# A change to a kernel

A Trainium2 kernel in raw Bass. Each change is traced through the code before it is run; then its result is given, and at the end why.

## The inputs

From the reference program:

~~~python
D_MODEL = 1024
BATCH = 1
SEQ = 512
DEPTH = 2
N_MIXERS = 2
PLE_DIM = 256
CONV_DIM = D_MODEL
CONV_WIDTH = 31
HEAD_DIM = 64
HEADS_PER_GROUP = 8
DILATION_GROUPS = ((128, 1), (512, 4), (2048, 16))
N_GROUPS = len(DILATION_GROUPS)
QKV_DIM = N_GROUPS * HEADS_PER_GROUP * HEAD_DIM
ATTN_OUT_DIM = HEADS_PER_GROUP * HEAD_DIM
BLOCK = 128
ROPE_THETA = 500000.0
ROT_DIM = HEAD_DIM // 4
EPS = 1e-6
NEG_INF = -1e30
N_CONV_LAYERS = (DEPTH + 1) // 2
N_ATTN_LAYERS = DEPTH // 2
OUT_SCALE = (2.0 * DEPTH) ** -0.5
PLE_SCALE = 0.5
DEPTH_2 = 1
CHUNK = 64
ATT_HEADS = 8
ATT_KV_HEADS = 2
ATT_HEAD_DIM = 64
IDX_HEADS = 8
IDX_HEAD_DIM = 64
TOPK_MAX = 256
Q_BLOCK = 128
MLSTM_HEADS = 4
MLSTM_QK_DIM = 64
MLSTM_V_DIM = 128
CONV_WIDTH_2 = 4
MIX_A = ATT_HEADS * ATT_HEAD_DIM
MIX_B = MLSTM_HEADS * MLSTM_V_DIM
D_FF = 2816
D_IN = sum(SPLIT_WIDTHS)
_drawn_inputs = setup_inputs
def setup_inputs(seed=0):
    out = dict(first_inputs(seed))
    for name, value in second_inputs(seed + 1).items():
        if name != "x":
            out[name + "_2"] = value
    return out
def setup_inputs(seed=0):
    import zlib
    import numpy as np
    out = dict(_drawn_inputs(seed))
    spreads = {}
    factors = {'norm_g': 7.191,
     'conv_dw_b': 5.406,
     'conv_ln_g': 8.0,
     'conv_ln_b': 8.0,
     'attn_q_norm': 8.0,
     'attn_k_norm': 8.0,
     'ple_norm_g': 33.731,
     'ffn1_norm_2': 5.276,
     'mix_norm_2': 3.849,
     'q_norm_2': 94.389,
     'k_norm_2': 92.637,
     'idx_k_norm_2': 112.232,
     'conv_b_2': 28.871,
     'b_i_2': 200.0,
     'b_f_2': 39.472,
     'm_head_norm_2': 64.0,
     'ffn2_norm_2': 23.702}
    for name, (base, spread) in spreads.items():
        noise = np.random.default_rng([zlib.crc32(name.encode()), seed]).standard_normal(out[name].shape)
        drawn = base * np.exp(spread * noise) if base else spread * noise
        out[name] = __import__('jax').numpy.asarray(drawn.astype(out[name].dtype))
    for name, factor in factors.items():
        out[name] = (out[name] * factor).astype(out[name].dtype)
    return out
~~~

## The kernel

This version passes the check below. Parts that the changes do not touch are left out, as marked.

~~~python
from collections import defaultdict
from contextlib import ExitStack, contextmanager
import numpy as np
import concourse.bass as bass
from concourse import mybir
P = 128
S = 512
D = 1024
KC = D // P
RING = 4
AHEAD = 3
EPS = 1e-6
NEG = -1e30
TAKEN = -3e38
CONV_W = 31
D_FF = 2816
FF = D_FF // P
HEAD = 64
# ... lines 19 to 37 left out
NPARAM = _at
LINE = 128
PARAM_ROW = -(-NPARAM // LINE) * LINE
CONSTS = {"ones": 0, "ident": 128, "head_ones": 256, "diag_block": 384, "diag_causal": 512}
NCONST = 640
N_TILES = 26 + 3 + 8 + 8 + 40 + 4 + 8 + (2 * FF + 24) + 40 + 8 + 8 + (2 * FF + 24)
# ... lines 44 to 50 stand in the diff
PI = 3.1415925
ROUND = 1.5 * 2.0 ** 23
TURN = (6.28125, 0.0019350051879882812, 3.019916e-07)
NEAR_TAPS = 3
PLE_AT = (2, 3, 4, 5)
PE_TAPS = [tuple(range(2, 2 + NEAR_TAPS))] * (KC - 1) + [tuple(range(2, 2 + KC))]
# ... lines 57 to 59 left out
CONV_DONE = {e: n + 1 for n, e in enumerate(CONV_ORDER)}
# ... lines 61 to 64 left out
    def at(self, sem, off=0):
        v = self.n.get(sem, 0) + off
        if self.i is not None and self.rate.get(sem, 0):
            if v <= 0 and not isinstance(sem, str):
                raise ValueError(f"a wait in a loop against {v}: {sem.name}")
            return self.i * self.rate[sem] + v
        return v
    def up(self, sem, by=1):
        self.n[sem] = self.n.get(sem, 0) + by
        return self.at(sem)
    @contextmanager
    def repeat(self, eng, times, rates):
        before = dict(self.n)
# ... lines 78 to 89 left out
GATE_TILE = 6
V_TILES = (7, 8, 9)
# ... lines 92 to 115 left out
def build(nc, weights, x_in, ple_in, pos_in, params_in, consts_in, masks_in, out, spill):
    ctx = ExitStack()
    with ctx:
# ... lines 119 to 123 left out
        X = sb("X", [P, KC, S])
# ... lines 125 to 133 left out
        w_hi = sb("w_hi", [P, RING, D], F32R)
        w_lo = sb("w_lo", [P, RING, D])
# ... lines 136 to 142 left out
        rx = sb("rx", [P, S])
        ps = ctx.enter_context(nc.psum_tensor("ps", [P, 8, S], F32))
# ... lines 145 to 170 left out
        mid_hi, mid_lo = scope(("mid_hi", [P, FF, S], F32R), ("mid_lo", [P, FF, S], F32R))
        m_hi, m_lo = scope(("m_hi", [P, KC, S], F32R), ("m_lo", [P, KC, S], F32R))
        with ExitStack() as s_mix:
# ... lines 174 to 180 left out
            with ExitStack() as s_ml:
                ml_U, ml_k, ml_m, ml_h, ml_EB, ml_cT = [s_ml.enter_context(nc.sbuf_tensor(n, sh, F32)) for n, sh in (
# ... lines 183 to 189 left out
        landed = [sem(f"landed{i}") for i in range(RING)]
# ... lines 191 to 193 left out
        stored, spilled, restored, x_kept, x_back = (sem(n) for n in (
            "stored", "spilled", "restored", "x_kept", "x_back"))
        hi_done = sem("hi_done")
        lo_landed = [sem(f"lo_landed{i}") for i in range(RING)]
        tile_done = sem("tile_done")
        read_out = sem("read_out")
# ... lines 200 to 339 left out
        def bank_of(tile):
            return (tile + 3) % 4
        def value_rows(c, g):
            return sq[:, 1, :] if g == 1 else tmp[:, 1, :]
        def slot_bank(j):
            return 7 * (j % 2)
# ... lines 346 to 357 left out
        def _(sp):
            for q in (2, 3):
                sp.dma_start(X[:, 2 * q:2 * q + 2, :], x_in[:, 2 * q:2 * q + 2, :]).then_inc(x_loaded[q], 16)
            for u in range(RING):
                sp.dma_start(w_raw[:, u, :], weights[u]).then_inc(landed[u], 16)
            sp.wait_ge(lo_landed[1], 16)
            for q in range(2):
                sp.dma_start(pl_raw[:, 2 * q:2 * q + 2, :], ple_in[q]).then_inc(ple_loaded, 16)
            sp.dma_start(par[:, PARAMS["w_mq"]:NPARAM], params_in[:, PARAMS["w_mq"]:NPARAM]).then_inc(late_loaded, 16)
            n_tiles = sum(TILES)
            with sp.Fori(1, n_tiles // RING) as i:
                for u in range(RING):
                    sp.wait_ge(lo_landed[u], 16 * i)
                    sp.dma_start(w_raw[:, u, :], weights[RING * i + u]).then_inc(landed[u], 16)
# ... lines 372 to 381 stand in the diff
                u = n % RING
                pool.wait_ge(hi_done, n + 1)
                pool.dma_start(w_lo[:, u, :], w_raw[:, u, :], accum_op=ALU.add).then_inc(lo_landed[u], 16)
            pool.dma_start(con[:, P:NCONST], consts_in[:, P:NCONST]).then_inc(con_loaded, 16)
            first = TILES0[4] + AHEAD + 1
            def y_low(c):
                pool.wait_ge(y_hi, c + 1)
                pool.dma_start(cv_yl[:, c % 2, PAD:PAD + S], cv_a[:, c % 2, :], accum_op=ALU.add).then_inc(y_lo, 16)
            def channel_sum(c):
# ... lines 391 to 393 left out
                else:
                    pool.wait_ge(sum_landed, 16 * c)
                    pool.dma_start(at_C[:, :], cv_Y[:, c, :], accum_op=ALU.add).then_inc(sum_landed, 16)
            def ple_low(m):
                pool.wait_ge(ple_hi, m + 1)
                pool.dma_start(pl_lo[:, m, :], pl_raw[:, m, :], accum_op=ALU.add).then_inc(ple_lo, 16)
            for n in range(RING):
                low(n)
            for c in range(KC):
                y_low(c)
                for n in range(3 if c < KC - 1 else 2):
                    low(RING + 3 * c + n)
# ... lines 406 to 409 left out
            for n in range(RING + 3 * KC - 1, first):
                low(n)
            pool.wait_ge(dve_out, PAIR_CLEARED)
            for c in range(4):
                for j in range(SLOTS):
                    if j in QK_TILES:
# ... lines 416 to 418 left out
                        pool.wait_ge(read_out, READ0[4] + SLOTS * c + j + 1)
# ... lines 420 to 429 left out
        def _(act):
# ... lines 431 to 437 left out
            def prep_hi():
# ... lines 439 to 441 left out
                if n >= RING:
                    act.wait_ge(tile_done, k.at("prep", 1 - RING))
                return copy(w_hi[:, s, :], w_raw[:, s, :])
            def prep_low():
                s = k.n.get("prep", 0) % RING
                act.activation(w_lo[:, s, :].bitcast(F32R), w_raw[:, s, :], ACT.Copy, scale=-1.0).then_inc(hi_done, 1)
# ... lines 448 to 461 left out
            def guess(bank, scale, made=None, times=1):
# ... lines 463 to 466 left out
                act.activation(r0[:, :], ps[:, bank, :], ACT.Ln, bias=col("eps"), scale=scale).then_inc(ln_done, 1)
                act.wait_ge(ln_done, k.up(ln_done))
                act.activation(r0[:, :], r0[:, :], ACT.Exp, scale=-0.5).then_inc(r0_done, 1)
                k.up(r0_done)
            def guess_var():
                act.wait_ge(var_done, k.up(var_done))
                link(act.activation(r0[:, :], var[:, :], ACT.Ln))
                act.activation(r0[:, :], r0[:, :], ACT.Exp, scale=-0.5).then_inc(r0_done, 1)
                k.up(r0_done)
            def square_x(m, n=1):
# ... lines 477 to 480 left out
                act.activation(out_t, X[:, m:m + n, :], ACT.Square).then_inc(x_squared, 1)
                k.up(x_squared)
                k.up(x_summed)
            def new_x(m, n, hi, gain, made, order=None):
                act.wait_ge(made, k.up(made))
                if hi is not None:
                    for j in range(m, m + n):
# ... lines 488 to 490 left out
                        act.activation(dst, src, ACT.Copy, scale=col(gain, j)).then_inc(split_hi, 1)
# ... lines 492 to 514 left out
            def adds_to_x(parts, hi, gain, squared=True, between=None, keep=False, ahead=0):
                for u in range(KC):
                    for _ in range(parts if u < KC - ahead else 0):
                        prep()
                    if between is not None:
                        between(u)
                    if squared:
                        new_x(u, 1, hi, gain, read_out)
                    if keep:
                        act.dma_start(spill[:, u:u + 1, :], X[:, u:u + 1, :]).then_inc(x_kept, 16)
            def ffn_up():
                logs()
                guess(4, 1.0 / D)
                with k.repeat(act, FF // 2, {scaled: 2, tmp_done: 2, gated: 2, split_hi: 2, **prep_rates(4)}) as i:
                    for j in range(2):
# ... lines 530 to 535 left out
                        copy(chunk(mid_hi, 2 * i + j), tmp[:, j:j + 1, :]).then_inc(split_hi, 1)
                        k.up(split_hi)
            for q in (0, 1):
                act.dma_start(X[:, 2 * q:2 * q + 2, :], x_in[:, 2 * q:2 * q + 2, :]).then_inc(x_loaded[q], 16)
# ... lines 540 to 543 left out
            act.activation(sq[:, :, :], X[:, 4:6, :], ACT.Square).then_inc(first_squared, 1)
            act.wait_ge(x_loaded[3], 16)
            for j in range(2):
                act.activation(tmp[:, j, :], X[:, 6 + j, :], ACT.Square).then_inc(first_squared, 1)
# ... lines 548 to 562 left out
            def conv_gate(c):
                act.wait_ge(tile_done, CONV_DONE["s", c])
# ... lines 565 to 575 left out
            for c in range(KC):
# ... lines 577 to 580 left out
                for n, t in enumerate(DVE_TAPS[c][0:2]):
                    act.activation(acc[:, n, t:S], cv_a[:, c % 2, 0:S - t], ACT.Copy if n else ACT.Identity,
                                   bias=0.0 if n else col("taps", 32 * c + CONV_W),
                                   scale=col("taps", 32 * c + CONV_W - 1 - t)).then_inc(taps_begun, 1)
# ... lines 585 to 601 left out
                act.wait_ge(tile_done, CONV_DONE["g", c])
# ... lines 603 to 609 left out
            def projected(t):
                act.wait_ge(tile_done, k.up(tile_done) if t else TILES0[1])
# ... lines 612 to 688 left out
            for c in range(4):
                a = c - 1
                for j in range(SLOTS):
# ... lines 692 to 698 left out
                    if j == GATE_TILE + 1:
                        act.wait_ge(read_out, k.at(read_out))
                        act.activation(at_SG[:, c % 2, :], at_SG[:, c % 2, :], ACT.Silu).then_inc(gated, 1)
# ... lines 702 to 719 left out
                    if j in QK_TILES:
                        if j == 0 and c:
                            act.wait_ge(read_out, k.at(read_out, -1))
                        act.wait_ge(tile_done, k.at(tile_done))
                        raw = at_raw[:, 6 * (c % 2) + QK_TILES.index(j), :]
                        copy(raw, ps[:, slot_bank(j), :]).then_inc(read_out, 1)
# ... lines 726 to 777 left out
            for t in range(13):
                if t == 2:
                    act.wait_ge(small_turned, 1)
                    act.activation(IW[:, :, 0:8], ps[:, 4, :].rearrange("p (b r) -> p b r", r=P)[:, :, 0:8],
                                   ACT.Copy, scale=(HEAD ** -0.5) * (8 ** -0.5)).then_inc(small_copied, 1)
# ... lines 783 to 809 left out
                if t >= RAW_TILES:
# ... lines 811 to 814 left out
                    act.wait_ge(tile_done, k.up(tile_done))
                    copy(first_out(t), ps[:, bank_of(TILES0[9] + t), :]).then_inc(read_out, 1)
# ... lines 817 to 830 left out
            for s_ in range(15):
# ... lines 832 to 866 left out
                if s_ < len(MIX_TILES):
                    act.wait_ge(tile_done, k.up(tile_done))
# ... lines 869 to 886 left out
            for step in range(SPARSE_PAIRS):
                if step and FILL[step - 1][0] != "pb":
                    kind, n = FILL[step - 1]
                    act.wait_ge(tile_done, TILES0[10] + FILL_NO[step - 1] + 1)
# ... lines 891 to 906 left out
                k.up(tile_done)
# ... lines 908 to 919 left out
            act.dma_start(X[:, 0:4, :], spill[:, 0:4, :]).then_inc(x_back, 16)
# ... lines 921 to 926 left out
            for m in range(4):
# ... lines 928 to 931 left out
                if m == 1:
                    act.dma_start(X[:, 4:8, :], spill[:, 4:8, :]).then_inc(x_back, 16)
            stage_end(act, "act", k, 11)
            begin(k, 12)
            adds_to_x(1, H_hi, "ffn2")
            stage_end(act, "act", k, 12)
            begin(k, 13)
            ffn_up()
            stage_end(act, "act", k, 13)
            begin(k, 14)
            adds_to_x(3, None, None, squared=False)
            stage_end(act, "act", k, 14)
        @block.vector
        def _(dve):
            k = Counts()
            k.up(x_summed)
            def link(instr):
                instr.then_inc(dve_chain, 1)
                dve.wait_ge(dve_chain, k.up(dve_chain))
            def prep():
                k.up("prep")
            def prep_rates(tiles):
                return {"prep": tiles}
            def newton(bank, scale, to, made=None, times=1):
                k.up(x_totalled if made is None else made, times)
                dve.wait_ge(ln_done, k.up(ln_done))
                link(dve.tensor_scalar(var[:, :], ps[:, bank, :], scale, EPS, ALU.mult, ALU.add))
                dve.wait_ge(r0_done, k.up(r0_done))
                refine(to)
            def refine(to):
                link(dve.tensor_tensor(to[:, :], r0[:, :], r0[:, :], ALU.mult))
                link(dve.scalar_tensor_tensor(to[:, :], to[:, :], -0.5, var[:, :], ALU.mult, ALU.mult))
                dve.scalar_tensor_tensor(to[:, :], to[:, :], 1.5, r0[:, :], ALU.add, ALU.mult).then_inc(rs_done, 1)
                dve.wait_ge(rs_done, k.up(rs_done))
            def head_var(bank):
                dve.wait_ge(sq_used, k.up(sq_used))
                dve.scalar_tensor_tensor(var[:, :], ps[:, bank, :], 1.0 / HEAD, ex[:, :], ALU.mult, ALU.add)\
# ... lines 969 to 998 left out
            def split(dst, src, hi):
                dve.wait_ge(split_hi, k.up(split_hi))
                dve.tensor_tensor(dst, src, hi.bitcast(F32), ALU.subtract).then_inc(split_lo, 1)
                k.up(split_lo)
            def normed(gain, hi=H_hi, lo=H_lo, between=()):
                for c in range(KC + 1):
                    if c < KC:
                        if c >= 2:
                            dve.wait_ge(split_lo, k.at(split_lo))
                        dve.scalar_tensor_tensor(tmp[:, c % 2, :], X[:, c, :], col(gain, c), rx[:, :], ALU.mult,
                                                 ALU.mult).then_inc(tmp_done, 1)
                        k.up(tmp_done)
                    if c:
                        split(lo[:, c - 1, :], tmp[:, (c - 1) % 2, :], hi[:, c - 1, :])
                    if c in between:
                        between[c]()
            def ple(pl_P, hi, lo, gain, order=None):
                prep()
                newton(4, 1.0 / D, rx)
                link(dve.memset(var[:, :], 0.0))
                for u in range(KC):
# ... lines 1020 to 1022 left out
                    dve.wait_ge(tile_done, k.up(tile_done))
                    dve.tensor_tensor(tmp[:, v, :], ps[:, bank_of(k.n["prep"] - AHEAD - 1), :], rx[:, :], ALU.mult)\
                        .then_inc(read_out, 1)
                    k.up(read_out)
                    if u:
                        split_x(u - 1, 1, hi, lo, gain, order, summed=u < KC - 1)
                    dve.wait_ge(gated, k.up(gated))
                    link(dve.tensor_tensor(tmp[:, v, :], sq[:, v, :], pl_P[:, u, :], ALU.mult))
# ... lines 1031 to 1037 stand in the diff
                    for _ in range(parts):
                        prep()
                    if u and squared:
# ... lines 1041 to 1047 stand in the diff
                    first = parts == 1 and u < KC - 1
                    if not first:
                        aside(u)
                    dve.wait_ge(tile_done, k.up(tile_done, parts))
                    add_x(u, 1, ps[:, bank:bank + 1, :], scale, read_out)
                    if first:
                        aside(u)
                if squared:
                    split_x(KC - 1, 1, hi, lo, gain)
            def ffn_up():
                newton(4, 1.0 / D, rx)
                with k.repeat(dve, FF // 2, {scaled: 2, read_out: 2, tmp_done: 2, gated: 2, split_hi: 2, split_lo: 2,
                                             tile_done: 4, **prep_rates(4)}) as i:
                    for j in range(2):
                        prep()
                        dve.wait_ge(tile_done, k.up(tile_done))
                        dve.tensor_tensor(sq[:, j, :], ps[:, bank_of(k.n["prep"] - AHEAD - 1), :], rx[:, :],
# ... lines 1065 to 1067 left out
                        dve.wait_ge(tile_done, k.up(tile_done))
                        dve.tensor_tensor(tmp[:, j, :], ps[:, bank_of(k.n["prep"] - AHEAD - 1), :], rx[:, :],
# ... lines 1070 to 1074 left out
                        split(chunk(mid_lo, 2 * i + j), tmp[:, j:j + 1, :], chunk(mid_hi, 2 * i + j))
# ... lines 1076 to 1082 left out
            for q, t in ((0, cv_a), (1, cv_acc)):
# ... lines 1084 to 1086 left out
                dve.tensor_tensor(t[:, 0, :], t[:, 0, :], t[:, 1, :], ALU.add).then_inc(first_summed, 1)
# ... lines 1088 to 1100 left out
            def add_diag(c):
                if c < KC - 1:
                    dve.wait_ge(diag_out, c + 1)
                else:
                    dve.wait_ge(tile_done, CONV_DONE["d", c])
                dve.tensor_tensor(cv_Y[:, c, :], running_sums(c)[:, 0, :], ps[:, 5, :], ALU.add).then_inc(y_done, 1)
                k.up(y_done)
            for c in range(KC):
# ... lines 1109 to 1118 left out
                for n, t in enumerate(DVE_TAPS[c]):
# ... lines 1120 to 1126 left out
                    dve.scalar_tensor_tensor(acc, a[:, 0:S - t], w, acc, ALU.mult, ALU.add).then_inc(dve_chain, 1)
# ... lines 1128 to 1180 left out
            dve.wait_ge(read_out, READ0[2])
# ... lines 1182 to 1206 left out
            def masked_pair(a, n):
# ... lines 1208 to 1210 left out
                for u in pair_units(n):
                    st = at_st[:, u % 4, :]
                    link(dve.tensor_tensor_reduce(
                        out=unit_home(a, u), in0=ps[:, score_bank(a, u), :], in1=at_mask[:, unit_rows(u)[1], :],
                        scale=HEAD ** -0.5, scalar=TAKEN, op0=ALU.add, op1=ALU.max, accum_out=st[:, 0:1]))
# ... lines 1216 to 1222 left out
            def values(c, g, ahead=1):
                dve.wait_ge(read_out, k.at(read_out, ahead - 1))
                dve.wait_ge(tile_done, k.at(tile_done, ahead))
                if g == 2 or g == 0 and c:
                    dve.wait_ge(v_turned, GROUPS * c + (g == 2))
                out, u_t, rows = value_rows(c, g), ps[:, slot_bank(V_TILES[g]), :], rx[:, :]
# ... lines 1229 to 1233 left out
            for c in range(4):
                a = c - 1
                for j in range(SLOTS):
# ... lines 1237 to 1239 left out
                    if pair is not None:
                        masked_pair(*pair)
                    prep()
                    if c == 0 and j == 0:
                        newton(4, 1.0 / D, rx)
# ... lines 1245 to 1250 stand in the diff
                        normal_pair(*pair)
                    if j - 1 in SUM_SLOT:
                        n = SUM_SLOT[j - 1]
                        raw, pair = at_raw[:, 6 * (c % 2) + n, :], at_pair[:, n % 2, :]
                        even, odd = ((at_C[:, :], at_S[:, :]), (at_T[:, 0, :], at_T[:, 1, :]))[n % 2]
                        dve.wait_ge(pair_loaded[n % 2], 64 * (3 * c + n // 2 + 1))
                        dve.tensor_tensor(pair, pair, odd, ALU.mult)
                        link(dve.tensor_tensor(raw, raw, even, ALU.mult))
                        link(dve.tensor_tensor(raw, raw, pair, ALU.add))
                        dve.tensor_tensor(raw, raw, rs[:, :], ALU.mult).then_inc(n_done, 1)
# ... lines 1261 to 1271 stand in the diff
            for n in range(1, PAIRS):
                masked_pair(3, n)
                normal_pair(3, n)
            gate(3)
            attention_over(k, unit=(m_done, e_done, p_done, t_done, o_done), pair=(s_done,))
# ... lines 1277 to 1279 left out
            for m in range(4):
# ... lines 1281 to 1283 left out
                dve.wait_ge(tile_done, k.up(tile_done))
# ... lines 1285 to 1299 left out
            adds_to_x(3, 0.5, H_hi, H_lo, "mix")
            stage_end(dve, "dve", k, 8)
            begin(k, 9)
            def first_raw(t):
                dve.wait_ge(tile_done, TILES0[9] + t + 1)
# ... lines 1305 to 1336 left out
            def masked(u):
# ... lines 1338 to 1343 left out
                link(dve.tensor_tensor_reduce(out=ds_P[:, u % 2, 0:n], in0=ps[:, 4 + u % 2, 0:n], in1=bias,
                                              scale=HEAD ** -0.5, scalar=TAKEN, op0=ALU.add, op1=ALU.max,
# ... lines 1346 to 1355 left out
            for t in range(13):
# ... lines 1357 to 1378 left out
                if t == MH + 1:
# ... lines 1380 to 1383 left out
                    dve.tensor_scalar(ml_g[:, 1, :], ml_g[:, 1, :], par[0:4, PARAMS["b_f"]:PARAMS["b_f"] + 1],
                                      None, ALU.add).then_inc(gates_in, 1)
# ... lines 1386 to 1403 left out
            for s_ in range(15):
                h, phase = divmod(s_, 3)
                if s_ - 1 in HEAD_SUMS:
                    dve.wait_ge(sq_used, k.up(sq_used))
                    dve.tensor_scalar(var[:, :], ps[:, 7, :], 1.0 / (P if HEAD_SUMS[s_ - 1][0] == "h" else HEAD), EPS,
                                      ALU.mult, ALU.add).then_inc(var_done, 1)
# ... lines 1410 to 1438 left out
                if s_ - 1 in HEAD_SUMS:
                    kind, m = HEAD_SUMS[s_ - 1]
                    head_newton()
                    if kind == "c":
                        src, gain = dsa_chunk(m)
# ... lines 1444 to 1458 left out
            def gate(step):
                m = FILL[step][1]
                dve.wait_ge(tile_done, TILES0[10] + FILL_NO[step] + 1)
# ... lines 1462 to 1473 left out
            for step in range(SPARSE_PAIRS):
                first = 2 * step + 2
# ... lines 1476 to 1481 left out
                if step + 1 < SPARSE_PAIRS:
                    normalise(first)
                    normalise(first + 1)
# ... lines 1485 to 1497 left out
            for m in range(4):
                prep()
                dve.wait_ge(gated, k.up(gated))
                dve.wait_ge(tile_done, k.up(tile_done))
# ... lines 1502 to 1504 left out
                dve.tensor_tensor(y, y, g, ALU.add).then_inc(tmp_done, 1)
# ... lines 1506 to 1509 left out
            begin(k, 12)
            dve.wait_ge(x_back, 32)
            adds_to_x(1, 1.0, H_hi, H_lo, "ffn2")
            stage_end(dve, "dve", k, 12)
            begin(k, 13)
# ... lines 1515 to 1521 stand in the diff
            k = Counts()
            k.up(x_summed)
            def tile(groups, arriving=None, room=None, between=None):
                s = k.n.get("tile", 0) % RING
                k.up("tile")
                pe.wait_ge(lo_landed[s], k.up(lo_landed[s], 16))
                for bank, first, last, blocks in groups:
                    if room is not None and bank in room:
                        pe.wait_ge(read_out, room[bank])
                    for n, (b, x_hi, x_lo) in enumerate(blocks):
                        if between is not None:
                            between(n)
                        if arriving is not None:
                            pe.wait_ge(split_lo, arriving[n])
                        wh = w_hi[:, s, b * P:(b + 1) * P]
                        wl = w_lo[:, s, b * P:(b + 1) * P].bitcast(F32R)
                        for q, (w, x) in enumerate(((wh, x_hi), (wh, x_lo), (wl, x_hi))):
                            mm = pe.matmul(ps[:, bank, :], w, x, start=first and n == 0 and q == 0,
                                           stop=last and n == len(blocks) - 1 and q == 2,
                                           skip_group_check=between is not None)
                mm.then_inc(tile_done, 1)
            def two_tiles(banks, hi, lo, arriving, order, first_done=None):
                slots = [(k.n["tile"] + n) % RING for n in range(2)]
                k.up("tile", 2)
                ready = [k.up(lo_landed[s], 16) for s in slots]
                for which, b in order:
                    if b == 0:
                        pe.wait_ge(lo_landed[slots[which]], ready[which])
                    pe.wait_ge(split_lo, arriving[b])
                    wh = w_hi[:, slots[which], b * P:(b + 1) * P]
                    wl = w_lo[:, slots[which], b * P:(b + 1) * P].bitcast(F32R)
                    for q, (w, x) in enumerate(((wh, hi), (wh, lo), (wl, hi))):
                        mm = pe.matmul(ps[:, banks[which], :], w, x[:, b, :], start=b == 0 and q == 0,
                                       stop=b == KC - 1 and q == 2, skip_group_check=True)
                    if b == KC - 1:
                        mm.then_inc(tile_done, 1)
                        if which == 0 and first_done is not None:
                            first_done()
            def first_tiles(arriving, late):
# ... lines 1561 to 1563 left out
                for n in range(KC + late):
                    for s in range(2):
# ... lines 1566 to 1572 left out
                        if n >= late:
                            if n == late:
                                pe.wait_ge(lo_landed[s], 16)
                            b = n - late
                            mm = pe.matmul(ps[:, s, :], w_lo[:, s, b * P:(b + 1) * P].bitcast(F32R), H_hi[:, b, :],
                                           start=False, stop=b == KC - 1, skip_group_check=True)
                            if b == KC - 1:
                                mm.then_inc(tile_done, 1)
            def by_turns():
                return [(which, b) for b in range(KC) for which in range(2)]
            def held_back(late, filling):
                first, second = [(0, b) for b in range(KC)], [(1, b) for b in range(KC)]
# ... lines 1585 to 1587 left out
            def blocks(hi, lo, n=KC, at=0, first=0):
                return [(first + b, hi[:, at + b, :], lo[:, at + b, :]) for b in range(n)]
            def single(hi, lo, arriving=None, least=0, between=None):
                pe.wait_ge(read_out, max(least, k.at(read_out, -3)))
                tile([(bank_of(k.n["tile"]), True, True, blocks(hi, lo))], arriving, between=between)
                k.up(read_out)
            def pair(hi, lo, arriving=None):
                pe.wait_ge(read_out, k.at(read_out, -1))
                for n in range(2):
                    tile([(bank_of(k.n["tile"]), True, True, blocks(hi, lo))], None if n else arriving)
# ... lines 1598 to 1609 left out
            def squared(n=KC):
                k.up(x_squared, n)
                k.up(x_summed, n)
            def ple(hi, lo, late, filling, least=(0,) * KC):
                pe.wait_ge(read_out, max(least[1], k.at(read_out, -2)))
                two_tiles([bank_of(k.n["tile"] + n) for n in range(2)], hi, lo, arrivals(), held_back(late, filling), norm)
                k.up(read_out, 2)
                for u in range(2, KC):
# ... lines 1618 to 1625 stand in the diff
                        made = [k.n[split_lo] - FF + 1 + KC * part + b for b in range(n)]
                        tile([(m % 4, part == 0, part == 2, blocks(mid_hi, mid_lo, n=n, at=KC * part))],
                             None if m else made)
                    k.up(read_out)
            def up():
                for u in range(2):
                    pe.wait_ge(read_out, k.at(read_out, -1))
                    tile([(bank_of(k.n["tile"]), True, True, blocks(H_hi, H_lo))], None if u else arrivals())
                    if u == 0:
                        norm()
                    tile([(bank_of(k.n["tile"]), True, True, blocks(H_hi, H_lo))])
                    k.up(read_out)
                with k.repeat(pe, FF // 2 - 1, {"tile": 4, read_out: 2, **{lo: 16 for lo in lo_landed}}):
                    for u in range(2):
                        pair(H_hi, H_lo)
                k.up(split_lo, FF)
# ... lines 1642 to 1668 left out
            for c in range(KC):
                if c + 1 < KC:
                    a = 2 * ((c + 1) % 2)
                    if c:
                        pe.wait_ge(read_out, READ0[0] + c)
# ... lines 1674 to 1688 left out
                else:
                    pe.wait_ge(diag_made, c + 1)
                    for n, (yh, yl) in enumerate(shifted):
                        for q, (low, y) in enumerate(((0, yh), (0, yl), (1, yh))):
                            mm = pe.matmul(ps[:, 5, :], diag(c, low, n), y, start=n == 0 and q == 0,
                                           stop=n == NEAR_TAPS - 1 and q == 2)
                    mm.then_inc(diag_out, 1)
# ... lines 1696 to 1722 left out
            pe.wait_ge(read_out, READ0[1] + 6)
# ... lines 1724 to 1755 left out
            def pair_scores(a, n):
# ... lines 1757 to 1763 left out
                for g in (1, 2):
                    for b in (3, 2, 1, 0):
                        for u in pair_units(n):
                            mm = far_scores(a, u, g, b)
                mm.then_inc(s_done, 1)
            def two_values(a, first):
# ... lines 1770 to 1773 left out
                pe.wait_ge(pt_done, UNITS * a + first + 2)
                r = unit_rows(first)[1]
                for b in (4, 5, 0, 1, 2, 3):
                    for u in (first, first + 1):
# ... lines 1778 to 1780 left out
                        mm = pe.matmul(ps[rows, 6, r * P + q0:r * P + q1],
# ... lines 1782 to 1784 left out
                        if b == 3:
                            mm.then_inc(o_done, 1)
            def turn_probs(a, u):
                pe.wait_ge(p_done, UNITS * a + u + 1)
                probs = unit_home(a, u)
                for n, b in enumerate((1, 0, 2, 3)):
                    mm = pe.transpose(ps[:, turned_bank(u), n * P:(n + 1) * P], probs[:, b * P:(b + 1) * P], ident)
                mm.then_inc(t_done, 1)
# ... lines 1793 to 1797 left out
            def turn_values(c, g):
# ... lines 1799 to 1803 left out
                for b in range(NQ):
                    v = value_rows(c, g)
                    mm = pe.transpose(ps[:, 1, b * P:(b + 1) * P], v[:, b * P:(b + 1) * P], ident)
                mm.then_inc(v_turned, 1)
            def first_projection(n, pairs):
                s = (k.n["tile"] + n // 2) % RING
                for b in pairs:
                    at = (4 * (n % 2) + b) * P
                    wh, wl = w_hi[:, s, at:at + P], w_lo[:, s, at:at + P].bitcast(F32R)
                    for q, (w, x) in enumerate(((wh, at_Yh), (wh, at_Yl), (wl, at_Yh))):
                        mm = pe.matmul(ps[:, n, :], w, x[:, b, :], start=b == 0 and q == 0, stop=b == 3 and q == 2,
# ... lines 1815 to 1857 left out
            for n in range(2):
                s = (k.n["tile"] + n) % RING
                pe.wait_ge(lo_landed[s], k.n[lo_landed[s]] + 16)
# ... lines 1861 to 1879 left out
            for n in range(4):
                mm = first_projection(n, (3,))
                if n % 2:
                    mm.then_inc(tile_done, 1)
# ... lines 1884 to 1906 left out
            def turn_values(h, bank):
# ... lines 1908 to 1910 left out
                for b in range(NQ):
                    mm = pe.transpose(ps[:, bank, b * P:(b + 1) * P], ml_U[:, 4 + h, b * P:(b + 1) * P], ident)
                mm.then_inc(v_turned, 1)
# ... lines 1914 to 1930 left out
            for t in range(13):
# ... lines 1932 to 1935 left out
                elif t == RAW_TILES:
                    pe.wait_ge(read_out, max(READ0[9] - 3 + bank_of(k.n["tile"]), k.at(read_out, -2)))
# ... lines 1938 to 1943 left out
                if t == 2:
                    pe.wait_ge(read_out, k.at(read_out, -2))
                    for b in range(NQ):
                        mm = pe.transpose(ps[:, 4, b * P:(b + 1) * P], ml_sm[:, b * P:(b + 1) * P], ident)
                    mm.then_inc(small_turned, 1)
# ... lines 1949 to 1963 left out
                if t == 9:
                    pe.wait_ge(rs_done, k.at(rs_done))
                    pe.wait_ge(gates_done, 1)
                    for b in range(NQ):
                        mm = pe.transpose(ps[:, 4, 4 * b:4 * b + 4], ml_g[:, 0, b * P:(b + 1) * P], ident[0:4, 0:4])
                    mm.then_inc(small_turned, 1)
# ... lines 1970 to 1982 left out
            for s_ in range(15):
# ... lines 1984 to 1993 left out
                if phase == 0 and h < MH:
# ... lines 1995 to 1999 left out
                    for n in range(2):
                        mm = pe.matmul(ps[:, 5 - n, :],
                                       ident[32 * n:32 * n + MH, 32 * n + h:32 * n + h + 1].to_broadcast([MH, P]),
                                       ml_m[32 * n:32 * n + MH, :], start=True, stop=True)
                    mm.then_inc(max_made, 1)
                if phase == 1 and h < MH:
                    pe.wait_ge(max_copied, h + 1)
                    pe.wait_ge(qk_copied, MH)
                    for b in range(NQ):
                        mm = pe.matmul(flat(ps[:, 4:7, :])[:, key_block(b)], ml_k[:, h, b * P:(b + 1) * P],
                                       ml_U[0:HEAD, h, b * P:S], start=True, stop=True)
                    mm.then_inc(kq_made, 1)
                if phase == 2 and h < MH:
                    if h:
                        pe.wait_ge(h_done, h)
                    for b in range(NQ):
                        pe.wait_ge(kq_done, NQ * h + b + 1)
                        for bank, w in ((2, ml_U[:, 4 + h, b * P:(b + 1) * P]), (3, ones)):
                            mm = pe.matmul(ps[:, bank, P * b:S], w, ml_E[:, key_block(b)], start=b == 0,
                                           stop=b == NQ - 1, skip_group_check=True)
                    mm.then_inc(sums_made, 1)
                if s_ == 9:
                    pe.wait_ge(var_done, k.at(var_done))
                    pe.wait_ge(read_out, k.at(read_out, -1))
                    for b in range(NQ):
                        mm = pe.transpose(ps[:, 7, b * P:(b + 1) * P], ds_kvi[:, 2, b * P:(b + 1) * P], ident)
                    mm.then_inc(v_turned, 1)
# ... lines 2027 to 2053 left out
            for step in range(SPARSE_PAIRS):
                both = [(u, *SPARSE_UNITS[u]) for u in (2 * step, 2 * step + 1)]
                for u, _, _, b in both:
                    pe.wait_ge(p_done, k.up(p_done))
                    for kb in range(b + 1):
                        mm = pe.transpose(ps[:, 6 + u % 2, kb * P:(kb + 1) * P],
                                          ds_P[:, u % 2, kb * P:(kb + 1) * P], ident)
                    mm.then_inc(t_done, 1)
# ... lines 2062 to 2068 left out
                for kb in range(b + 1):
                    for u, c, half, _ in both:
                        rows = slice(HEAD * half, HEAD * half + HEAD)
                        mm = pe.matmul(ps[rows, 2 + b % 2, c * P:(c + 1) * P],
# ... lines 2073 to 2075 left out
                        if kb == b:
                            mm.then_inc(o_done, 1)
# ... lines 2078 to 2082 left out
            for m in range(4):
# ... lines 2084 to 2086 left out
                tile([(4 * (m % 2) + 2 + n, True, True, blocks(ya_hi, ya_lo, n=4, first=4 * n)) for n in range(2)])
# ... lines 2088 to 2091 left out
            pe.wait_ge(read_out, max(READ0[12] - 1, k.at(read_out, -2)))
            two_tiles([bank_of(k.n["tile"] + n) for n in range(2)], m_hi, m_lo, arrivals(2), held_back(2, 4))
            k.up(read_out, 2)
            for u in range(2, KC):
                single(m_hi, m_lo, None, READ0[12] - 1 if u < 4 else 0)
            squared()
            k.up(split_lo, KC)
            stage_end(pe, "pe", k, 12)
            begin(k, 13)
# ... lines 2101 to 2107 stand in the diff
    return w.reshape(k // P, P, m // P, P).transpose(2, 1, 0, 3)
def _cols(v):
    return np.asarray(v).reshape(-1, P).T
def kernel(x, p, positions, norm_g, conv_w_in, conv_dw, conv_dw_b, conv_ln_g, conv_ln_b, conv_w_out, attn_w_in,
           attn_q_norm, attn_k_norm, attn_w_out, ple_w_proj, ple_norm_g, ple_w_gate, ffn1_norm_2, ffn1_w_gate_2,
# ... lines 2113 to 2130 left out
def _arrays(x, p, positions, norm_g, conv_w_in, conv_dw, conv_dw_b, conv_ln_g, conv_ln_b, conv_w_out, attn_w_in,
# ... lines 2132 to 2137 left out
    at = [0]
# ... lines 2139 to 2183 left out
    parts = {"v": _tiles(mv), "o": _tiles(mo), "q": _tiles(q[:, heads]),
# ... lines 2185 to 2250 left out
~~~

## The check

Each version is built for the chip and then run in the instruction-level simulator with its race detector on. The run must end, and the outputs must be finite and agree with the reference within bounds. A version can fail by a data race, a semaphore race, a deadlock, NaN or inf, wrong values, a read of memory that it has not written, or a refusal by the build. The simulator fills memory that was never written with NaN and refuses most reads of bytes that still belong to an earlier tile.

## Change 1, to the kernel above

~~~diff
--- before.py
+++ after.py
@@ -44,7 +44,7 @@
 READS = (8, 8, 8, 8, 40, 4, 8, FF, 8, 28, 16, 4, 8, FF, 8)
 TILES = (26, 3, 8, 8, 40, 4, 8, 2 * FF, 24, 28, 16, 4, 8, 2 * FF, 24)
 TILES0 = [sum(TILES[:n]) for n in range(15)]
-READ0 = [4 + sum(READS[:n]) for n in range(15)]
+READ0 = [4 + sum(READS[:n]) for n in range(16)]
 LAST = 14
 BARRIERS = ()
 PAIR_CLEARED = 1
@@ -372,10 +372,14 @@
             for n in range(n_tiles // RING * RING, n_tiles + AHEAD):
                 sp.wait_ge(lo_landed[n % RING], 16 * (n // RING))
                 sp.dma_start(w_raw[:, n % RING, :], weights[n % N_TILES]).then_inc(landed[n % RING], 16)
-            for m in range(KC):
+            for m in range(KC - 1):
                 sp.wait_ge(read_out, READ0[LAST] + m + 1)
                 sp.dma_start(out[:, m:m + 1, :], X[:, m:m + 1, :]).then_inc(stored, 16)
-            sp.wait_ge(stored, 16 * KC)
+            for n in range(2):
+                at = slice(S // 2 * n, S // 2 * (n + 1))
+                sp.wait_ge(read_out, READ0[LAST] + KC + n)
+                sp.dma_start(out[:, KC - 1:KC, at], X[:, KC - 1:KC, at]).then_inc(stored, 16)
+            sp.wait_ge(stored, 16 * (KC + 1))
         @block.gpsimd
         def _(pool):
             def low(n):
@@ -1031,7 +1035,7 @@
                     add_x(u, 1, tmp[:, v:v + 1, :], 1.0, x_new)
                 sum_x()
                 split_x(KC - 1, 1, hi, lo, gain, order)
-            def adds_to_x(parts, scale, hi, lo, gain, squared=True, between=None, moved=()):
+            def adds_to_x(parts, scale, hi, lo, gain, squared=True, between=None, moved=(), tiles=KC):
                 if squared:
                     link(dve.memset(var[:, :], 0.0))
                 def aside(u):
@@ -1041,7 +1045,7 @@
                         split_x(u - 1, 1, hi, lo, gain)
                     if between is not None:
                         between(u)
-                for u in range(KC):
+                for u in range(tiles):
                     bank = bank_of(k.n["prep"] - AHEAD) if parts == 1 else u % 4
                     if u < len(moved):
                         bank += moved[u]
@@ -1245,6 +1249,10 @@
                         link(dve.tensor_scalar(ex[:, :], var[:, :], EPS, None, ALU.mult))
                     if j == V_TILES[0]:
                         values(c, 0)
+                    if j == GATE_TILE:
+                        dve.wait_ge(read_out, k.at(read_out))
+                        dve.wait_ge(tile_done, k.at(tile_done, 1))
+                        dve.tensor_tensor(at_SG[:, c % 2, :], ps[:, slot_bank(j), :], rx[:, :], ALU.mult).then_inc(read_out, 1)
                     if j - 1 in SUM_SLOT:
                         head_newton()
                     if pair is not None:
@@ -1261,11 +1269,7 @@
                         dve.wait_ge(n_done, k.up(n_done))
                     k.up(tile_done)
                     k.up(read_out)
-                    if j == GATE_TILE:
-                        dve.wait_ge(read_out, k.at(read_out, -1))
-                        dve.wait_ge(tile_done, k.at(tile_done))
-                        dve.tensor_tensor(at_SG[:, c % 2, :], ps[:, slot_bank(j), :], rx[:, :], ALU.mult).then_inc(read_out, 1)
-                    elif j in V_TILES[1:]:
+                    if j in V_TILES[1:]:
                         values(c, V_TILES.index(j), 0)
                     if a >= 0 and j == 7:
                         gate(a)
@@ -1515,7 +1519,12 @@
             ffn_up()
             stage_end(dve, "dve", k, 13)
             begin(k, 14)
-            adds_to_x(3, 0.5, None, None, None, squared=False)
+            adds_to_x(3, 0.5, None, None, None, squared=False, tiles=KC - 1)
+            for n in range(2):
+                at = slice(S // 2 * n, S // 2 * (n + 1))
+                dve.wait_ge(tile_done, sum(TILES) - 2 + n)
+                dve.scalar_tensor_tensor(X[:, KC - 1, at], ps[:, (KC - 1) % 4 + n, at], 0.5, X[:, KC - 1, at], ALU.mult,
+                                         ALU.add).then_inc(read_out, 1)
             stage_end(dve, "dve", k, 14)
         @block.tensor
         def _(pe):
@@ -1618,8 +1627,22 @@
                     single(hi, lo, None, least[u])
                 squared()
                 k.up(split_lo, KC)
-            def down(first, last_pair):
-                for m in range(KC):
+            def last_in_halves(m):
+                slots = [(k.n["tile"] + n) % RING for n in range(3)]
+                k.up("tile", 3)
+                for u in slots:
+                    pe.wait_ge(lo_landed[u], k.up(lo_landed[u], 16))
+                for n in range(2):
+                    at = slice(S // 2 * n, S // 2 * (n + 1))
+                    for b in range(FF):
+                        u, w = slots[b // KC], slice(b % KC * P, b % KC * P + P)
+                        wh, wl = w_hi[:, u, w], w_lo[:, u, w].bitcast(F32R)
+                        for q, (a, x) in enumerate(((wh, mid_hi), (wh, mid_lo), (wl, mid_hi))):
+                            mm = pe.matmul(ps[:, m % 4 + n, at], a, x[:, b, at], start=b == 0 and q == 0,
+                                           stop=b == FF - 1 and q == 2)
+                    mm.then_inc(tile_done, 1)
+            def down(first, last_pair, halves=False):
+                for m in range(KC - halves):
                     pe.wait_ge(read_out, max(first if m // 2 % 2 == last_pair // 2 else first - 1, k.at(read_out, -3)))
                     for part in range(3):
                         n = min(KC, FF - KC * part)
@@ -2101,7 +2124,9 @@
             up()
             stage_end(pe, "pe", k, 13)
             begin(k, 14)
-            down(READ0[14], bank_of(TILES0[14] - 2))
+            down(READ0[14], bank_of(TILES0[14] - 2), halves=True)
+            pe.wait_ge(read_out, READ0[15] - 5)
+            last_in_halves(KC - 1)
             stage_end(pe, "pe", k, 14)
 def _tiles(w):
     k, m = w.shape
~~~

### Trace

1. The hunks in order.
 - `READ0` gets a 16th entry, used as `READ0[15]`.
 - SP's final stores: seven whole rows of `X`, then row 7 in two 256-column halves. Semaphores `read_out`, `stored`.
 - DVE `adds_to_x` gains `tiles=KC`, which bounds the `u` loop.
 - DVE attention loop: the `GATE_TILE` product into `at_SG` moves ahead of `head_newton` and the pair work. Semaphores `read_out`, `tile_done`; bank `slot_bank(6)` = 0.
 - The old gate block goes, and `elif` becomes `if`.
 - DVE stage 14: seven rows by `adds_to_x`, then two half adds from banks 3 and 4.
 - PE: new `last_in_halves`, using three ring slots, banks `m % 4 + n` and two `tile_done` increments; `down` gains `halves`.
 - PE stage 14 calls both, with a wait on `READ0[15] - 5`.

2. Constants. `TILES` sums to 26+3+8+8+40+4+8+44+24+28+16+4+8+44+24 = 289, and `TILES0[14]` = 265. `READS` sums to 8+8+8+8+40+4+8+22+8+28+16+4+8+22+8 = 200. With the leading 4, `READ0[14]` = 196 and `READ0[15]` = 204.

3. SP stores. Row m waits for `read_out` at 196+m+1, so rows 0 to 6 wait for 197 to 203. The halves wait for 204 and 205. DVE makes seven increments in `adds_to_x` and then two, reaching 203, 204 and 205. The left half is stored from columns 0:256 while DVE may write 256:512, so the bytes are disjoint. The final wait is 16*9 against 7+2 = 9 stores. This hunk closes.

4. DVE `adds_to_x(..., tiles=KC - 1)`. With `squared=False` neither `split_x` nor a trailing call runs, and `between` is None. For u = 0 the wait is on 268, and for u = 6 on 286. Banks run 0,1,2,3,0,1,2. The `aside` and `prep` counts only affect Python counters, now 21 rather than 24, and the last stage has no later stage reading them in the printed lines. `stage_end` is left out. This closes on what is printed.

5. `tile_done` at the end. Tiles 265 to 285 bring it to 286. `last_in_halves` adds one per half: 287, then 288. DVE waits for `sum(TILES) - 2 + n`, which is 287 and 288. Each half add therefore starts after its own half's last matmul; the Trainium skill's TensorE page says matmuls complete in program order. The adds read banks 3 and 4, and half 0's read of bank 3 runs beside PE writes to bank 4, which are different banks. Operands are legal: one PSUM input, one SBUF input, fp32.

6. The moved gate product. Old: after `k.up(tile_done)` and `k.up(read_out)`, waits at offsets -1 and 0. New: before them, waits at 0 and +1. The values are identical. `at_SG[:, c % 2]` was last used by `gate(c-2)` at j == 7 of c-1, earlier on DVE. ACT's Silu at `GATE_TILE + 1` waits on `read_out` and still follows it. Could the earlier wait for tile 6 make a cycle with the pair work now behind it? That needs PE's slot order, which is left out. `values(c, 0)` at j = 7 waits at the same early place for its own tile. This is not settled either way by printed lines.

7. PE wait before the last tile. In `down`, row m waits at least `k.at(read_out, -3)`, that is 196+m-3. Row 4 waits 197 (row 0 read bank 0), row 5 waits 198 and row 6 waits 199. The same rule for row 7, whose first half goes to bank 7 % 4 = 3 last read by row 3, gives 200. The new wait is `READ0[15] - 5` = 199. Row 3's add makes `read_out` 200, as SP's `READ0[LAST] + m + 1` confirms for m = 3. So 199 shows only that row 2's bank has been read.
   Does another wait order it? The waits between are `lo_landed` for slots 2, 3 and 0, which come from ACT and Pool; the printed `prep_hi` waits on `tile_done`, not on DVE. PE's earlier waits stop at 199. Nothing printed orders DVE's read of bank 3 for row 3 before the `start=True` matmul on bank 3. In time the read is likely over, since rows 4 to 6 take 66 blocks of three matmuls, but the order is not enforced.

8. Ring slots under the halves. Tiles 286, 287 and 288 sit in slots 2, 3 and 0. Both halves read all three, since b runs from 0 to 21 with `u = slots[b // KC]`. What frees a slot? ACT's `prep_hi` for tile n waits `act.wait_ge(tile_done, k.at("prep", 1 - RING))`, that is n - 3, meaning that tile n-4 has been consumed, and then writes `w_hi[:, s, :]`; `prep_low` writes `w_lo[:, s, :]`.
   ACT's stage 14 still runs `adds_to_x(3, ...)` for KC rows, 24 preps. DVE's `k.n["prep"] - AHEAD` shows that preparation runs 3 tiles ahead, so indices 268 to 291. SP's loop to `n_tiles + AHEAD` = 292 loads raw data for 289, 290 and 291.
   - Prep 289: slot 1, waits 286; its tile 285 is done. Safe.
   - Prep 290: slot 2, waits 287. The count 287 formerly meant that tile 286 was consumed. Now it comes after the first half, with the second half about to read slot 2.
   - Prep 291: slot 3, waits 288, reached after the second half. Safe, and no hang, as the count tops out at 288.

9. Following prep 290. Its raw tile is loaded once `lo_landed[2]` reaches 16*72, when tile 286's low part has landed, so long before. With `squared=False`, `keep=False` and `between=None` there is no other wait in ACT's loop. ACT is thus released by the first half's `mm.then_inc(tile_done, 1)` and rewrites `w_hi[:, 2, :]`, then `w_lo[:, 2, :]`. PE at that moment begins the second half with b = 0 to 7, all reading `w_hi[:, 2, ...]` and `w_lo[:, 2, ...]`. No wait stands between them. The Trainium skill's architecture page says that engines run in parallel and synchronise only through semaphores, so this is an unordered write against reads of the same SBUF bytes.

10. The rest. The first half starts bank 3 columns 0:256 and the second bank 4; separate banks keep one start flag from clearing the other's bits. Bank 4 was last read in stage 13's norm, before the `split_lo` values that PE waits on. `mid_hi` and `mid_lo` for all 22 chunks were awaited at m = 0. `lo_landed` counts rise once per slot.

11. Weighing. Two orders are missing: bank 3 one read short (199 against 200), and slot 2 rewritten while the second half reads it. The second overlaps in time on ordinary schedules, and would also give wrong columns 256:512 of row 7, but the race detector should meet the conflict before values are compared. The unseen `begin` and the slot order in step 6 are the remaining doubt. The forecast is a data race.

Verdict before the run: it fails with a data race (chance of passing: 4 in 100).

### Result

The version failed with a data race.

~~~text
PsumBankConflict: PSUM bank conflict (core 0): PE WRITE(ps) and the earlier DVE READ(ps) both use PSUM bank 3, partitions 0-31, and nothing orders them: the earlier instruction is DVE instruction #1536 and engine PE is only synchronized with DVE instructions through #1535.
Prior Instruction I-6348 : DVE TensorScalarPtr wait:S[tile_done]>=277 out=[dt.float32@X_set+1536:[[4096, 128], [1, 512]]] in=[dt.float32@ps_set+1536:[[4096, 128], [1, 512]], 0.5, dt.float32@X_set+1536:[[4096, 128], [1, 512]]] op0=AluOpType.mult reverse0=False op1=AluOpType.add reverse1=False apply_transpose=False is_tensor_scalar_addr=False is_scalar_tensor_tensor=True is_tensor_tensor_scan=False negate_second_output=False  update:S[read_out]++1
Current Instruction I-13625 :  PE Matmult wait:S[lo_landed0]>=1168 out=[dt.float32@ps_set+1536:[[4096, 128], [1, 256]]] in=[dt.float32r@mid_hi_set:[[11264, 128], [1, 256]], dt.float32r@w_hi_set+2048:[[4096, 128], [1, 128]]] start_tensor_calc=True stop_tensor_calc=False tile_size=(128, 128) tile_position=(0, 0) 
~~~

## Trying a fix

Step 7 found this: DVE #1536, row 3's add waiting for 277, still reads bank 3; PE's `READ0[15] - 5` is 199, so PE knows only #1535. The wait needs 200. Step 9's slot rewrite remains: prep 290 must wait for 288, both halves.

~~~diff
--- before.py
+++ after.py
@@ -445,5 +445,5 @@
                 act.wait_ge(landed[s], k.up(landed[s], 16))
                 if n >= RING:
-                    act.wait_ge(tile_done, k.at("prep", 1 - RING))
+                    act.wait_ge(tile_done, k.at("prep", 1 - RING + (k.n.get("prep", 0) == sum(TILES) + 1)))
                 return copy(w_hi[:, s, :], w_raw[:, s, :])
             def prep_low():
@@ -2126,5 +2126,5 @@
             begin(k, 14)
             down(READ0[14], bank_of(TILES0[14] - 2), halves=True)
-            pe.wait_ge(read_out, READ0[15] - 5)
+            pe.wait_ge(read_out, READ0[15] - 4)
             last_in_halves(KC - 1)
             stage_end(pe, "pe", k, 14)
~~~

Count 200 is row 3's own increment, which needs only tiles already issued, so PE cannot hang there. Prep 290 now waits for 288, the second half's signal, which does not depend on that prep; prep 291 already waits for 288. Every other prep keeps its count. The remaining risk is that left-out lines advance `prep` differently, or that another fault lies behind these two; both look small. Chance of passing: 90 in 100.

The patched version passed the check.

The pass bears out that count 200 orders bank 3, curing the reported fault. "still reads bank 3" claims too much: the message shows a missing order.

"must wait for 288" is one cure; a separate semaphore for the first half's signal was another, if the second half's end then brought `tile_done` to the 288 that prep 291 waits for. Prep 290 gives up its overlap with the second half. That line, which rests on left-out `prep` counting, was not tested alone; the patched version was not run on a chip.

## Why change 1 failed

The deciding rule comes from the message (nothing orders the two) and from the Trainium skill's PSUM page: two engines in one bank and quadrant at once raise an error. In the kernel before change 1, `down` ran row 7 itself, and `k.at(read_out, -3)` gave 203 - 3 = 200.

On a chip the collision is unlikely, because after 199 PE still runs row 6's 66 matmuls; that timing was not run. The slot 2 rewrite would likely give wrong numbers there; not run.

The trace in hindsight. The forecast was right: step 7's missing order, 199 against 200, is the one that the check reported.

Steps 8 and 9 named a second fault, prep 290 released by the first half's 287. No message shows it. Step 11 expected slot 2 to overlap on ordinary schedules; the check stopped at the first matmul of the first half, before the count 287 that releases prep 290. The patched version removes both, so its pass does not tell whether the check would have reported the slot.

Step 6 rested on PE's left-out slot order. The failing run got as far as the last tile, and the patched version keeps the moved gate product, so no hang came of it. Step 4 left `stage_end` unseen, and step 11 `begin`; neither stopped the patched version.

To carry over. When a loop's last trip is peeled off, recompute the loop's own relative wait (here `k.at(read_out, -3)`) for that trip. When parts that all read the same ring slots each raise the tile completion count, recheck every wait that took that count as slot release.
